# Gated pooling and state-space mixer with residuals, normalisation and squared-ReLU MLP

A Trainium2 kernel in Tile, and a series of changes to it. Each change is traced through the code, then its result is given.

The kernel processes 384 tokens, 256 prompt and 128 sample, through a pooling branch and a convolution and state-space branch, merges them under sigmoid gates, and applies an output projection and an MLP. Each large fp32 product is three fp32r matmuls over a high and a low part, made by ScalarE and VectorE and accumulated in PSUM. Before the MLP, `early_turn` and `late_turn` transpose blocks of `x1` into `ss` PSUM tiles, of which six can live at once, and `hi` and `lo` split them into `xs2`. Meanwhile `prod` accumulates the first two up-projection tiles, `ups[0]` and `ups[1]`, in one bank each, prompt columns `0:TP` separately from sample columns `TP:T` for the low values of `k`. Tile's semaphores order producers and consumers, and the chains through `last[0]`, `ca[0]` and `cd[0]` fix the issue order of the instructions they link on TensorE, ScalarE and VectorE.

## The inputs

The reference program's inputs, by name, type and shape:

~~~text
x_prompt: float32 [1, 256, 2048]
x_sample: float32 [8, 16, 2048]
state_pool: float32 [1, 8, 15, 2048]
state_conv: float32 [1, 8, 3, 6144]
state_ssm: float32 [1, 8, 64, 64, 128]
w_in: float32 [1, 2048, 16448]
pool_w: float32 [1, 4, 512, 512]
pool_scale: float32 [1, 2048]
conv_w: float32 [1, 4, 6144]
conv_b: float32 [1, 6144]
dt_bias: float32 [1, 64]
a_log: float32 [1, 64]
d_skip: float32 [1, 64]
ssd_norm: float32 [1, 4096]
w_pool_proj: float32 [1, 2048, 2048]
w_ssd_proj: float32 [1, 4096, 2048]
w_out: float32 [1, 2048, 2048]
g_mix_pre: float32 [1, 2048]
g_mix_post: float32 [1, 2048]
w_up: float32 [1, 2048, 8192]
w_down: float32 [1, 8192, 2048]
g_mlp_pre: float32 [1, 2048]
g_mlp_post: float32 [1, 2048]
~~~

## The kernel

This version passes the check below. Parts that the changes do not touch are left out, as marked.

~~~python
from contextlib import ExitStack, nullcontext
import concourse.bass as bass
import concourse.tile as tile
from concourse import mybir
F32 = mybir.dt.float32
F32R = mybir.dt.float32r
I32 = mybir.dt.int32
AF = mybir.ActivationFunctionType
ALU = mybir.AluOpType
PSUM = bass.MemoryType.PSUM
DRAM = bass.MemoryType.DRAM
P = 128
T = 384
TP = 256
NB = 8
TS_ = 16
DM = 2048
KD = DM // P
G = 8
NH = 64
EPS = 1e-6
WINDOWS = (2, 4, 8, 16)
MAGIC = 1597463007.0
NWARM = 8
C_IDENT, C_ONES, C_MASK, C_CM, C_BM = 0, 128, 256, 768, 1024
C_RC, C_SCAN, C_END = 1032, 1096, 1504
V_GPRE, V_GMLP, V_PSC, V_CW, V_CB, V_NRM, V_DSK, V_DTB, V_ALOG, V_END = 0, 16, 32, 48, 240, 288, 320, 352, 353, 384
def build(ctx, tc, io):
    nc = tc.nc
    v, s, te, gp, sy = nc.vector, nc.scalar, nc.tensor, nc.gpsimd, nc.sync
    consts = ctx.enter_context(tc.tile_pool(name="consts", bufs=1))
    wpool = ctx.enter_context(tc.tile_pool(name="wpool", bufs=3))
    psm = ctx.enter_context(tc.tile_pool(name="psm", bufs=2, space=PSUM))
    pss = ctx.enter_context(tc.tile_pool(name="pss", bufs=6, space=PSUM))
    dram = ctx.enter_context(tc.tile_pool(name="dram", bufs=1, space=DRAM))
    cst = consts.tile([P, C_END], F32, name="cst")
    onesr = consts.tile([P, P], F32R, name="onesr")
    vec = consts.tile([P, V_END], F32, name="vec")
    ident = cst[:, C_IDENT : C_IDENT + P]
    ones = cst[:, C_ONES : C_ONES + P]
    def mmtile(name):
        return psm.tile([P, 512], F32, tag="mm", name=name)
    def sstile(name):
        return pss.tile([P, 512], F32, tag="ss", name=name)
    def behind(ins):
        return nullcontext() if ins is None else tc.issue_after(ins.ins)
    def wfetch(src, name):
        w = wpool.tile([P, 1024], F32, tag="w", name=f"w_{name}")
        sy.dma_start(w, src)
        return w, name
    def wsplit(f):
        w, name = f
        h = wpool.tile([P, 1024], F32R, tag="wh", name=f"wh_{name}")
        l = wpool.tile([P, 1024], F32R, tag="wl", name=f"wl_{name}")
        s.activation(h, w, AF.Copy)
        v.tensor_tensor(l, w, h.bitcast(F32), ALU.subtract)
        return h, l
    def wload(src, name):
        return wsplit(wfetch(src, name))
    def mm3(out, wh, wl, xh, xl, first, last, **how):
        te.matmul(out, wh, xh, start=first, stop=False, **how)
        te.matmul(out, wh, xl, start=False, stop=False, **how)
        return te.matmul(out, wl, xh, start=False, stop=last, **how)
# ... lines 64 to 66 left out
    def half(o, q, wl_, rhs):
        h, l = wl_
        with behind(last[0] if chain[0] else None):
            for k in range(8):
                i = q * 8 + k
                c = slice(k * P, k * P + P)
                ins = mm3(o, h[:, c], l[:, c], rhs[i][0], rhs[i][1], i == 0, i == len(rhs) - 1)
        last[0] = ins
    queue, ready = [], []
    def take(src, name):
        if not queue and not ready:
            return wload(src, name)
        while queue and len(ready) < 3:
            ready.append((queue[0][1], wload(*queue.pop(0))))
        got, hl = ready.pop(0)
        assert got == name, (got, name)
        return hl
    def proj(units, rhs, name):
        o = bank[0](f"pj_{name}")[:, :T]
        for q, src in enumerate(units):
            half(o, q, take(src, f"{name}_{q}"), rhs)
        return o
    def moving(o, units, lhs, tail, done, pool=None, own=0, hook=None, mid=None):
        nk = 2 * len(units)
        n = len(units)
        def mm(b, wh, wl, k, k2):
            t = slice(b * P, b * P + P)
            c = slice(k2 * 512, k2 * 512 + 512)
            mh, ml = lhs[k][0][:, t], lhs[k][1][:, t]
            te.matmul(o[b], mh, wh[:, c], start=k == 0, stop=False)
            te.matmul(o[b], mh, wl[:, c], start=False, stop=False)
            last[0] = te.matmul(o[b], ml, wh[:, c], start=False, stop=k == nk - 1)
        for kp in range(n - tail):
            wh, wl = take(*units[kp])
            with behind(last[0] if chain[0] else None):
                for k2 in range(2):
                    for b in range(3):
                        mm(b, wh, wl, kp * 2 + k2, k2)
            if hook and kp in hook:
                hook[kp]()
        w = [wload(*units[kp]) for kp in range(n - tail, n - own)]
        for kp in range(n - own, n):
            f, name = wfetch(*units[kp])
            h = pool.tile([P, 1024], F32R, name=f"eh_{name}")
            l = pool.tile([P, 1024], F32R, name=f"el_{name}")
# ... lines 112 to 114 left out
        for b in range(3):
            for i, (wh, wl) in enumerate(w):
                if mid and (b, i) in mid:
                    mid[b, i]()
                with behind(last[0] if mid else None):
# ... lines 120 to 122 left out
    def three(name):
        return [sstile(f"{name}_{b}") for b in range(3)]
    def newton(y, a, hm):
        v.tensor_scalar(y.bitcast(I32), hm.bitcast(I32), -0.5, MAGIC - 2.0**22 - 2.0**30, ALU.mult, ALU.add)
        for _ in range(3):
            v.tensor_tensor(a, y, y, ALU.mult)
            v.tensor_tensor(a, a, hm, ALU.mult)
            v.scalar_tensor_tensor(out=y, in0=a, scalar=1.5, in1=y, op0=ALU.add, op1=ALU.mult)
        return y
    def norm_bc(pool, sumsq, n, name, after=None):
        h = pool.tile([P, T], F32R, tag="nr", name=f"nh_{name}", bufs=2)
        l = pool.tile([P, T], F32R, tag="nr", name=f"nl_{name}", bufs=2)
# ... lines 135 to 137 left out
        with behind(after):
            te.matmul(o, onesr, h, start=True, stop=False)
            te.matmul(o, onesr, l, start=False, stop=True)
        hm = sumsq
        v.tensor_scalar(hm, o, -0.5 / n, -0.5 * EPS, ALU.mult, ALU.add)
        a = pool.tile([P, T], F32, tag="nr", name=f"na_{name}", bufs=2)
        y = pool.tile([P, T], F32, tag="nr", name=f"ny_{name}", bufs=2)
        return newton(y, a, hm)
    a_scr = [dram.tile([P, T], F32, name=f"a_scr{i}") for i in range(32)]
    ma_scr = [dram.tile([P, 3, 512], F32, name=f"ma_scr{i}") for i in range(4)]
    gb_scr = [dram.tile([P, 3, 512], F32, name=f"gb_scr{i}") for i in range(4)]
    b_scr = [dram.tile([P, 2, P], F32, name=f"b_scr{i}") for i in range(G)]
    x_scr = [dram.tile([P, 2, 2, P], F32, name=f"x_scr{i}") for i in range(16)]
    cum_scr = dram.tile([NH, T], F32, name="cum_scr")
    dec_scr = dram.tile([NH, NB], F32, name="dec_scr")
    win = io["w_in"]
    def in_units(i):
        return [win[i - 4, 0], win[i - 4, 1]]
    main = ExitStack()
    small = main.enter_context(tc.tile_pool(name="small", bufs=1, side="right"))
    xgp = main.enter_context(tc.tile_pool(name="xgp", bufs=1, side="right"))
    rstd = small.tile([P, T], F32, name="rstd")
    yx = small.tile([P, 56], F32, name="yx")[:, :3]
    xg, xr = [], []
    pha = ExitStack()
    pa = pha.enter_context(tc.tile_pool(name="pha", bufs=2, reuse_waits="tile"))
    warm = pa.tile([P, 512], mybir.dt.bfloat16, name="warm", bufs=1)
# ... lines 165 to 167 left out
    for _ in range(NWARM):
        te.matmul(wt, warm[:, :P], warm, start=True, stop=True)
    x0 = pa.tile([P, KD + T], F32, name="x0g", bufs=1)
    sy.dma_start(x0, io["x0g"])
    xr.append(x0[:, KD:])
    eu, xs3 = {}, []
    def eload(k, n):
        w = wpool.tile([P, 1024], F32, tag="w", name=f"w_e{k}")[:, : n * T]
        sy.dma_start(w.rearrange("p (k n) -> p k n", k=n), io["w_e"][k : k + n].rearrange("k p n -> p k n"))
        eu[k] = w, n
    def xload(k):
        x = pa.tile([P, T], F32, name=f"x{k}", bufs=1)
        sy.dma_start(x, io["xT"][k])
        xr.append(x)
    def tload(b):
        x = pa.tile([P, DM], F32, name=f"xt{b}", bufs=1)
        sy.dma_start(x, io["x_tok"][b])
        xs3.append(x)
# ... lines 186 to 200 left out
    def xsplit(k):
        x = xr[k]
        h = xgp.tile([P, T], F32R, name=f"xgh{k}")
        l = xgp.tile([P, T], F32R, name=f"xgl{k}")
        g1 = x0[:, k : k + 1]
        s.activation(h, x, AF.Copy, scale=g1)
        v.scalar_tensor_tensor(out=l, in0=x, scalar=g1, in1=h.bitcast(F32), op0=ALU.mult, op1=ALU.subtract)
        xg.append((h, l))
    early = [sstile(f"pj_p{n}")[:, :T] for n in range(3)]
    turn = [None]
    def esplit(k):
        w, n = eu[k]
        h = wpool.tile([P, 1024], F32R, tag="wh", name=f"wh_e{k}")[:, : n * T]
        l = wpool.tile([P, 1024], F32R, tag="wl", name=f"wl_e{k}")[:, : n * T]
        if k == 0:
            v.tensor_copy(h, w)
        else:
            turn[0] = s.activation(h, w, AF.Copy)
        v.tensor_tensor(l, w, h.bitcast(F32), ALU.subtract)
        return h, l
    def eprod(k, j, hl):
        h, l = hl
        col = lambda n: slice(j * T + n * P, j * T + n * P + P)
        xh, xl = xg[k]
        if k == 0:
            for a, b in ((h, xh), (h, xl), (l, xh)):
                for n in range(3):
                    te.matmul(early[n], a[:, col(n)], b, start=a is h and b is xh, stop=False)
            return
        for n in range(3):
            last[0] = mm3(early[n], h[:, col(n)], l[:, col(n)], xh, xl, False, k == KD - 1)
    sx, hx, ax = (pa.tile([P, 3], F32, name=f"{n}x", bufs=1) for n in ("s", "h", "a"))
    def square(b, ins):
        with behind(ins):
            s.activation(xs3[b], xs3[b], AF.Square, accum_out=sx[:, b : b + 1])
# ... lines 236 to 252 left out
    dgh = pa.tile([P, 3, P], F32R, name="dgh", bufs=1)
    dgl = pa.tile([P, 3, P], F32R, name="dgl", bufs=1)
# ... lines 255 to 262 left out
    bc = sstile("bc_x")[:, :T]
    te.matmul(bc, onesr, dgh.rearrange("p b t -> p (b t)"), start=True, stop=False)
    te.matmul(bc, onesr, dgl.rearrange("p b t -> p (b t)"), start=False, stop=True)
    s.copy(rstd, bc)
    pha.close()
    tok = small.tile([P, 11, NH], F32, name="tok")
    decb = small.tile([P, NH, NB], F32, name="decb")
    with tc.tile_pool(name="phc", bufs=1, reuse_waits="tile") as pc, tc.tile_pool(name="phc2", bufs=2, reuse_waits="tile") as pc2:
        pst = pc.tile([P, KD, NB, 15], F32, name="pst")
        gp.dma_start(pst, io["state_pool"])
        bufs = []
        for i in range(2):
            b = pc.tile([P, 640], F32, name=f"pbuf{i}")[:, :519]
            gp.memset(b[:, :15], 0.0)
            bufs.append(b)
        A = [
            (pc.tile([P, T], F32R, name=f"ah{n}"), pc.tile([P, T], F32R, name=f"al{n}")) for n in range(KD)
        ]
        dd = [[None] * 4 for _ in range(4)]
        def pool_tile(gi, k4):
# ... lines 283 to 287 left out
            sv = bf[:, 271:].rearrange("p (b t) -> p b t", b=NB)
            v.tensor_tensor(pv, ps[:, :TP], rstd[:, :TP], ALU.mult)
            v.tensor_tensor(
                sv[:, :, 15:],
                ps[:, TP:].rearrange("p (b t) -> p b t", b=NB),
                rstd[:, TP:].rearrange("p (b t) -> p b t", b=NB),
                ALU.mult,
            )
            s.copy(sv[:, :, :15], pst[:, k])
            stg = pc2.tile([P, 9, 15], F32, tag="stg", name=f"pstg{k}")
# ... lines 298 to 301 left out
            while sh < w:
                nx = pc2.tile([P, 519], F32, tag="win", name=f"win{k}_{sh}")
                lo = 2 * sh - 1
                v.tensor_tensor(nx[:, lo:], cur[:, lo:], cur[:, lo - sh : 519 - sh], ALU.add)
                cur, sh = nx, sh * 2
            d = pc2.tile([P, T], F32, tag="d", name=f"d{k}")
            v.scalar_tensor_tensor(
                out=d[:, :TP], in0=cur[:, 15:271], scalar=1.0 / w, in1=pv, op0=ALU.mult, op1=ALU.subtract
            )
            v.scalar_tensor_tensor(
                out=d[:, TP:].rearrange("p (b t) -> p b t", b=NB),
                in0=cur[:, 271:].rearrange("p (b t) -> p b t", b=NB)[:, :, 15:],
                scalar=1.0 / w,
# ... lines 315 to 321 left out
            h = pc.tile([P, T], F32R, tag=f"dh{k4}", name=f"dh{k}", bufs=1)
            l = pc.tile([P, T], F32R, tag=f"dl{k4}", name=f"dl{k}", bufs=1)
# ... lines 324 to 326 left out
        def pool_map(gi, after=None):
            for hf in range(2):
                h, l = wload(io["pool_w"][gi, hf], f"pw{gi}_{hf}")
                for n2 in range(2):
                    n = gi * 4 + hf * 2 + n2
                    o = sstile(f"pw{n}")[:, :T]
                    with behind(after):
                        for k in range(4):
                            c = slice((n2 * 4 + k) * P, (n2 * 4 + k + 1) * P)
                            mm3(o, h[:, c], l[:, c], dd[gi][k][0], dd[gi][k][1], k == 0, k == 3)
                    ah, al = A[n]
# ... lines 338 to 342 left out
        def gate_a(nb):
            o = three(f"pj_ga{nb}")
            sg = pc2.tile([P, 3, 512], F32, tag="sg", name=f"sg{nb}", bufs=1)
            def done(b):
                s.activation(sg[:, b], o[b], AF.Sigmoid, scale=yx[:, b : b + 1])
            moving(o, [(io["w_ga"][nb, kp], f"ga{nb}_{kp}") for kp in range(8)], xg, 0, done)
            return sg
        def pool_out(nb, sg):
            o = three(f"pj_pp{nb}")
            def done(b):
                v.tensor_tensor(sg[:, b], o[b], sg[:, b], ALU.mult)
                gp.dma_start(ma_scr[nb][:, b], sg[:, b])
            moving(o, [(io["w_pp"][nb, kp], f"pp{nb}_{kp}") for kp in range(8)], A, 0, done)
        def dt_phase(pb):
            ps = mmtile("pj_dt")[:, :T]
            for q in range(2):
                w = wpool.tile([P, 1024], F32, tag="w", name=f"w_dt{q}")
                hl = wpool.tile([P, 8, 2, NH], F32R, tag="wh", name=f"wh_dt{q}")
# ... lines 361 to 368 left out
            n64 = lambda nm: pb.tile([NH, T], F32, name=nm)
# ... lines 370 to 372 left out
            nA = pb.tile([NH, 1], F32, name="nA")
# ... lines 374 to 395 left out
            tot = pb.tile([NH, 1], F32, name="tot")
            v.tensor_tensor(tot, cum[:, 127:128], cum[:, 255:256], ALU.add)
            v.tensor_scalar(nb[:, :P], cum[:, :P], cum[:, 127:128], -1.0, ALU.subtract, ALU.mult)
            v.tensor_scalar(we[:, :P], cum[:, :P], tot, -1.0, ALU.subtract, ALU.mult)
            v.tensor_scalar(we[:, P:TP], cum[:, P:TP], cum[:, 255:256], -1.0, ALU.subtract, ALU.mult)
            cs = cum[:, TP:].rearrange("h (b t) -> h b t", b=NB)
            last = cs[:, :, TS_ - 1 : TS_]
            v.tensor_tensor(
                we[:, TP:].rearrange("h (b t) -> h b t", b=NB), last.to_broadcast([NH, NB, TS_]), cs, ALU.subtract
            )
            s.activation(we, we, AF.Exp)
            v.tensor_tensor(dtw, dt, we, ALU.mult)
            s.activation(nb[:, TP:], cum[:, TP:], AF.Exp)
            dec = pb.tile([NH, NB], F32, name="dec")
            s.activation(dec, last.squeeze(2), AF.Exp)
            sy.dma_start(dec_scr, dec)
            sy.dma_start(decb, dec_scr.partition_broadcast(P))
            srcs = [cum[:, i * P : i * P + P] for i in range(3)] + [dt[:, i * P : i * P + P] for i in range(3)]
            srcs += [dtw[:, i * P : i * P + P] for i in range(3)] + [nb[:, :P], nb[:, TP:]]
            return srcs
        def dt_turn(srcs):
            for r in range(2):
                part = srcs[r * 8 : r * 8 + 8]
                o = sstile(f"tk{r}")
                for i, a in enumerate(part):
                    te.transpose(o[:, i * NH : i * NH + NH], a, ident[:NH, :NH])
                v.tensor_copy(
                    tok[:, r * 8 : r * 8 + len(part), :].rearrange("p a h -> p (a h)"), o[:, : len(part) * NH]
                )
        for gi in range(4):
            for k4 in range(4):
                pool_tile(gi, k4)
                if gi and k4 == 0:
                    if gi == 1:
                        sg = gate_a(0)
# ... lines 431 to 439 left out
    def gate_b(nb, pool, tag, hook=None):
        o = three(f"pj_gb{nb}")
        n = NB * 256 if tag == "hs" else 1536
        t = pool.tile([P, n], F32, tag=tag, name=f"gbt{nb}")[:, :1536].rearrange("p (b n) -> p b n", b=3)
        def done(b):
            s.activation(t[:, b], o[b], AF.Sigmoid, scale=yx[:, b : b + 1])
            gp.dma_start(gb_scr[nb][:, b], t[:, b])
        moving(o, [(io["w_gb"][nb, kp], f"gb{nb}_{kp}") for kp in range(8)], xg, 0, done, hook=hook)
    with tc.tile_pool(name="phd", bufs=2, reuse_waits="tile") as pd, tc.tile_pool(
        name="phd1", bufs=1, reuse_waits="tile"
    ) as pd1:
        cst_ = pd1.tile([P, 48, 9, 3], F32, name="cstate")
        gp.dma_start(cst_, io["state_conv"])
        cbuf = []
        for i in range(3):
            b = pd1.tile([P, 24, 19], F32, name=f"cbuf{i}")
# ... lines 456 to 458 left out
        for i in range(2):
            bst.append(pd1.tile([P, 4, P], F32R, name=f"bst{i}"))
        seg = lambda a: a.rearrange("p (b t) -> p b t", b=24)
        ncv = [0]
        def conv_in(ui, c):
            ps = proj(in_units(ui), xg, f"x{c}")
            b = cbuf[ncv[0] % 3]
            ncv[0] += 1
            v.tensor_tensor(b[:, :, 3:], seg(ps), seg(rstd), ALU.mult)
            s.copy(b[:, 16:, :3], cst_[:, c, 1:])
            s.copy(b[:, 1:16, :3], b[:, 0:15, 16:])
            s.copy(cst_[:, c], b[:, 15:, 16:])
            return b
        def taps(b, c, tag, nb):
            a = pd.tile([P, T], F32, tag="cacc", name=f"cacc{c}")
            w = lambda j: vec[:, V_CW + c * 4 + j : V_CW + c * 4 + j + 1]
            s.activation(seg(a), b[:, :, 0:16], AF.Copy, scale=w(0))
            for j in range(1, 4):
                v.scalar_tensor_tensor(
                    out=seg(a), in0=b[:, :, j : j + 16], scalar=w(j), in1=seg(a), op0=ALU.mult, op1=ALU.add
                )
            o = pd.tile([P, T], F32, tag=tag, name=f"xs{c}", bufs=nb)
            s.activation(o, a, AF.Silu, bias=vec[:, V_CB + c : V_CB + c + 1])
            return o
        def conv(ui, c, tag, nb):
            return taps(conv_in(ui, c), c, tag, nb)
        def lump(fn):
            with behind(last[0]):
                last[0] = fn()
        class Pair:
            pass
        def pload(S):
            S.hs = pd.tile([P, NB, 2 * P], F32, tag="hs", name=f"hs{S.nm}")
            sy.dma_start(S.hs, io["ssm"][S.qd])
        def cload(S):
            S.cbcs = []
            for q in range(2):
                cbc = pd.tile([P, 2, T], F32, tag="cbc", name=f"cbc{S.nm}_{q}")
                sy.dma_start(cbc, cum_scr[S.h0 + q * 2 : S.h0 + q * 2 + 2, :].partition_broadcast(P))
                S.cbcs.append(cbc)
        def t_trB(D):
            D.tr = sstile(f"trB{D.g}")
            for b in range(3):
                i = te.transpose(D.tr[:, b * P : b * P + P], D.BT[:, b * P : b * P + P], ident)
            return i
        def t_cb(D):
            D.cb = sstile(f"cb{D.g}")
            for sb, t0, c0, n in ((0, 0, 0, 256), (1, P, 256, P), (2, TP, T, P)):
                i = te.matmul(
                    D.cb[:, c0 : c0 + n], D.BT[:, sb * P : sb * P + P], D.CT[:, t0 : t0 + n], start=True, stop=True
                )
            return i
        def t_trx(S):
            S.trs = []
            for j in S.js:
                tr = sstile(f"trx{S.g}_{j}")
                for b in range(3):
                    i = te.transpose(tr[:, b * P : b * P + P], S.D.xs[j][:, b * P : b * P + P], ident)
                S.trs.append(tr[:, :T].rearrange("p (b h q) -> p b h q", b=3, h=2))
            return i
        def t_yi(S):
            S.yi = S.py[:, 256:]
            for c in range(4):
                for r in range(2):
                    i = te.matmul(
                        S.yi[c * 32 : c * 32 + 32, :],
                        S.D.Cm[:, r, c * 32 : c * 32 + 32],
                        S.hs[:, 2 * c + r, :],
                        start=r == 0,
                        stop=r == 1,
                    )
            return i
        def t_yT(S):
            S.Ys = []
            for q in range(2):
                Y = sstile(f"Y{S.nm}_{q}")
                i = te.transpose(Y[:, TP:T], S.yis[:, q], ident)
                S.Ys.append(Y)
            return i
        def t_Y(S):
            for q, Y in enumerate(S.Ys):
                for sb, e0, c0, n in ((0, 0, 0, TP), (1, TP, P, P), (2, T, TP, P)):
                    for c in range(4):
                        i = te.matmul(
# ... lines 543 to 546 left out
                            stop=sb > 0,
                            skip_group_check=True,
                        )
            return i
        def t_pp(S, py):
            S.pp = py[:, :256]
            for q in range(2):
                for b in range(2):
                    for c in range(4):
                        c4 = slice(c * 32, c * 32 + 32)
                        i = te.matmul(
                            S.pp[c4, q * P : q * P + P],
# ... lines 559 to 564 left out
        def bside(D):
            D.Bk = pd.tile([P, 2, P], F32, tag="Bk", name=f"Bk{D.g}")
            s.copy(D.Bk.rearrange("p b n -> p (b n)"), D.tr[:, :TP])
            Bhl = pd.tile([P, 2, P], F32R, tag="Bhl", name=f"Bhl{D.g}", bufs=1)
            s.activation(Bhl[:, 0, :], D.tr[:, TP:T], AF.Copy)
            v.tensor_tensor(Bhl[:, 1, :], D.tr[:, TP:T], Bhl[:, 0, :].bitcast(F32), ALU.subtract)
            bscr = b_scr[D.g]
            sy.dma_start(bscr, Bhl.bitcast(F32))
# ... lines 573 to 579 left out
        def cside(D):
            D.Cm = pd.tile([P, 2, P], F32, tag="Cm", name=f"Cm{D.g}")
            v.tensor_tensor(
                D.Cm,
                D.CT[:, TP:].unsqueeze(1).to_broadcast([P, 2, P]),
                cst[:, C_CM : C_CM + 256].rearrange("p (a t) -> p a t", a=2),
                ALU.mult,
            )
        def mside(D):
            D.cbm = pd.tile([P, 512], F32, tag="cbm", name=f"cbm{D.g}")
            v.tensor_tensor(D.cbm, D.cb, cst[:, C_MASK : C_MASK + 512], ALU.mult)
        def xside(S):
            S.xdt = pd.tile([P, 2, 3, P], F32, tag="xdt", name=f"xdt{S.nm}")
            S.xdw = pd.tile([P, 2, 3, P], F32, tag="xdw", name=f"xdw{S.nm}")
# ... lines 594 to 601 left out
            S.yis = pd.tile([P, 2, P], F32, tag="yis", name=f"yis{S.nm}", bufs=1)
# ... lines 603 to 608 left out
            xhl = pd.tile([P, 2, 2, P], F32R, tag="xhl", name=f"xhl{S.nm}", bufs=1)
# ... lines 610 to 613 left out
            S.xst = pd.tile([P, 4, 2 * P], F32R, tag="xst", name=f"xst{S.nm}", bufs=1)
# ... lines 615 to 620 left out
        def eside(S, q):
            if q == 0:
                S.E = pd.tile([P, 4, 512], F32, tag="E", name=f"E{S.nm}", bufs=1)
            for hh in (q * 2, q * 2 + 1):
                ch = S.cbcs[q][:, hh % 2]
                s.activation(S.E[:, hh, P:TP], ch[:, P:TP], AF.Exp, bias=tok[:, 9, S.h0 + hh : S.h0 + hh + 1])
                for b, e0 in enumerate((0, TP, T)):
                    s.activation(
                        S.E[:, hh, e0 : e0 + P],
# ... lines 630 to 635 left out
            s.activation(Eq[:, :, :P], Eq[:, :, :P], AF.Exp, scale=-1.0)
            s.activation(Eq[:, :, TP:], Eq[:, :, TP:], AF.Exp, scale=-1.0)
            v.tensor_tensor(Eq, Eq, S.D.cbm.unsqueeze(1).to_broadcast([P, 2, 512]), ALU.mult)
        def dside(S):
            v.tensor_tensor(
                S.hs.rearrange("p b (h q) -> p b h q", h=4),
                S.hs.rearrange("p b (h q) -> p b h q", h=4),
                decb[:, S.h0 : S.h0 + 4, :].rearrange("p h b -> p b h").unsqueeze(3).to_broadcast([P, NB, 4, 64]),
                ALU.mult,
            )
        def state(S):
            def t_su():
                hs = S.hs.rearrange("p (r h) n -> p h r n", h=2)
                for r2 in (0, 2):
                    su = [sstile(f"su{S.nm}_{r2}_{h}") for h in range(2)]
                    for r in range(2):
                        for h in range(2):
                            t = slice(h * 64, h * 64 + 64)
                            i = te.matmul(
                                su[h][:, r * 256 : r * 256 + 256],
                                S.D.bs[t, r2 + r, :],
                                S.xst[t, r2 + r, :],
                                start=True,
                                stop=True,
                            )
                    for h in range(2):
# ... lines 662 to 666 left out
        def final(S):
            D, g = S.D, S.g
            pe = pd.tile([P, 2, P], F32, tag="pe", name=f"pe{S.nm}", bufs=1)
# ... lines 670 to 672 left out
            if S.jp == 0:
                D.ssum = pd.tile([P, T], F32, tag="ssum", name=f"ssum{g}", bufs=1)
            for q, j in enumerate(S.js):
# ... lines 676 to 687 left out
                else:
                    qs = pd.tile([P, T], F32, tag="ysq", name=f"ysq{g}_{j}", bufs=1)
                    s.activation(qs, z, AF.Square)
                    gp.tensor_tensor(D.ssum, D.ssum, qs, ALU.add)
        def finish(D):
            bc = norm_bc(pd, D.ssum, 512, f"g{D.g}", last[0])
            for j in range(4):
                i = D.g * 4 + j
                z = D.zs[j]
                v.scalar_tensor_tensor(
                    out=z, in0=z, scalar=vec[:, V_NRM + i : V_NRM + i + 1], in1=bc, op0=ALU.mult, op1=ALU.mult
                )
                gp.dma_start(a_scr[i], z)
        def pair(D, jp):
            S = Pair()
            S.D, S.g, S.jp, S.js = D, D.g, jp, (jp * 2, jp * 2 + 1)
            S.nm, S.qd = f"{D.g}_{jp}", D.g * 2 + jp
            S.h0 = S.qd * 4
            return S
        chain[0] = True
        for g in range(G):
            cs = [32 + g, 40 + g] + [g * 4 + j for j in range(4)]
# ... lines 710 to 713 left out
        for g in range(G + 1):
# ... lines 715 to 729 left out
            D = Pair()
# ... lines 731 to 747 left out
            S = D.p[0]
# ... lines 749 to 767 left out
            def zproj(j):
                ps = proj(in_units(u0 + 6 + j), xg, f"z{g}_{j}")
                z = pd.tile([P, T], F32, tag="zs", name=f"zs{g}_{j}", bufs=7)
                v.tensor_tensor(z, ps, rstd, ALU.mult)
                s.activation(z, z, AF.Silu)
                D.zs.append(z)
# ... lines 774 to 796 left out
    def merge():
        for i in range(4):
# ... lines 799 to 803 left out
            h = mp.tile([P, T], F32R, name=f"mh{n}")
            l = mp.tile([P, T], F32R, name=f"ml{n}")
# ... lines 806 to 808 left out
        if len(ms_) == KD:
            mp.tile([P, 120], F32, name="pad_m")
    mpool = ExitStack()
    with ExitStack() as phe:
        pe1 = phe.enter_context(tc.tile_pool(name="phe", bufs=1, reuse_waits="tile"))
        pe2 = phe.enter_context(tc.tile_pool(name="phe2", bufs=3, reuse_waits="tile"))
        pe4 = phe.enter_context(tc.tile_pool(name="phe4", bufs=1, reuse_waits="tile"))
        ab = []
        def aload():
            for i in (len(ab), len(ab) + 1):
                a = pe2.tile([P, T], F32, tag="ar", name=f"ar{i}")
                sy.dma_start(a, a_scr[i])
                h = pe1.tile([P, T], F32R, name=f"abh{i}")
                l = pe1.tile([P, T], F32R, name=f"abl{i}")
                s.activation(h, a, AF.Copy)
                v.tensor_tensor(l, a, h.bitcast(F32), ALU.subtract)
                ab.append((h, l))
# ... lines 826 to 829 left out
        mp = mpool.enter_context(tc.tile_pool(name="mp", bufs=1, side="right", reuse_waits="tile"))
        for nb in range(4):
            ma = mp.tile([P, 3, 512], F32, tag="mar", name=f"mar{nb}", bufs=1)
            gb = pe4.tile([P, 1536], F32, tag="gbt", name=f"gbr{nb}").rearrange("p (b n) -> p b n", b=3)
# ... lines 834 to 836 left out
            def done(b):
                v.tensor_tensor(gb[:, b], o[b], gb[:, b], ALU.mult)
                v.tensor_tensor(ma[:, b], ma[:, b], gb[:, b], ALU.add)
            moving(o, [(io["w_ssd"][nb, kp], f"sp{nb}_{kp}") for kp in range(16)], ab, 0, done, hook={3: merge} if nb else None)
            mtok[0] = ma
    res = ctx.enter_context(tc.tile_pool(name="res", bufs=1, reuse_waits="tile"))
    x1 = res.tile([P, 3, DM], F32, name="x1")
    r2 = res.tile([P, T], F32, name="r2")
    root = [None, None]
    def postnorm(pool, st, b, name, doubled=False):
        pre, ms, rt, y = (pool.tile([P, 1], F32, tag=f"n{i}", name=f"n{i}_{name}{b}", bufs=3) for i in range(4))
# ... lines 848 to 859 left out
        return y
    blk = lambda i: slice(i * 512, i * 512 + 512)
    for b in range(3):
        sy.dma_start(x1[:, b, :], io["x_tok"][b])
    NE = 4
    pg0 = ctx.enter_context(tc.tile_pool(name="pg0", bufs=1, reuse_waits="tile"))
    xs2 = []
    def xtiles(pool, n):
        for _ in range(n):
            k = len(xs2)
            xs2.append((pool.tile([P, T], F32R, name=f"x1h{k}"), pool.tile([P, T], F32R, name=f"x1l{k}")))
    xtiles(pg0, NE)
    with tc.tile_pool(name="phf", bufs=1, side="right", reuse_waits="tile") as pf, tc.tile_pool(
        name="phf2", bufs=2, side="right", reuse_waits="tile"
    ) as pf2:
        hm = pf.tile([P, 3, DM], F32, name="hm")
        st = pf.tile([P, 3, 4], F32, name="st1")
        st2 = pf.tile([P, 3, 4], F32, name="st2")
        phk = ExitStack()
        pk = phk.enter_context(tc.tile_pool(name="phk", bufs=1, reuse_waits="tile"))
        ys = [None] * 3
        ca, cd = [None], [None]
        def act(fn):
            with behind(ca[0]):
                ca[0] = fn()
        def dve(fn):
            with behind(cd[0]):
                cd[0] = fn()
        def residual(b, i):
            xb = x1[:, b, blk(i)]
            dve(
                lambda: v.scalar_tensor_tensor(
                    out=xb, in0=hm[:, b, blk(i)], scalar=ys[b], in1=xb, op0=ALU.mult, op1=ALU.add
                )
            )
        def square(b, i):
            q = pf2.tile([P, 512], F32, tag="q", name=f"q2_{b}_{i}", bufs=1)
            act(lambda: s.activation(q, x1[:, b, blk(i)], AF.Square, accum_out=st2[:, b, i : i + 1]))
        A, L = [], []
        def turn(o, blocks, ks):
            with behind(last[0]):
                j = 0
                for k in ks:
                    for b in blocks:
                        i = te.transpose(o[:, j * P : j * P + P], x1[:, b, k * P : k * P + P], ident)
                        j += 1
            last[0] = i
        def early_turn():
            j = len(A)
            A.append(sstile(f"trm{j}"))
            turn(A[j], (0, 1), (2 * j, 2 * j + 1))
        def late_turn():
            i = len(L)
            L.append(sstile(f"trl{i}"))
            turn(L[i], (2,), range(4 * i, 4 * i + 4))
        def part(k, late):
            i = k % 4 if late else k % 2
            o = L[k // 4] if late else A[k // 2]
            t = slice(TP, T) if late else slice(0, TP)
            n = P if late else TP
            g1 = vec[:, V_GMLP + k : V_GMLP + k + 1]
            return o[:, i * n : i * n + n], xs2[k][0][:, t], xs2[k][1][:, t], g1
        def hi(ks, late):
            for k in ks:
                src, h, l, g1 = part(k, late)
                act(lambda: s.activation(h, src, AF.Copy, scale=g1))
        def lo(ks, late):
            for k in ks:
                src, h, l, g1 = part(k, late)
                dve(
                    lambda: v.scalar_tensor_tensor(
                        out=l, in0=src, scalar=g1, in1=h.bitcast(F32), op0=ALU.mult, op1=ALU.subtract
                    )
                )
        def first_turns():
            early_turn()
            early_turn()
            hi(range(4), False)
            lo(range(4), False)
        for nb in range(4):
            gpo = pf2.tile([P, 512], F32, tag="gpo", name=f"gpo{nb}", bufs=1)
# ... lines 941 to 943 left out
            def scaled(b, nb, o, gpo):
                return v.tensor_tensor(hm[:, b, blk(nb)], o[b], gpo, ALU.mult)
            def done(b):
                q = pf2.tile([P, 512], F32, tag="q", name=f"q1_{nb}_{b}", bufs=1)
                sq = lambda: s.activation(q, o[b], AF.Square, accum_out=st[:, b, nb : nb + 1])
                if nb < 3:
                    sq()
                    scaled(b, nb, o, gpo)
                    return
                act(sq)
                with behind(ca[0]), behind(cd[0]):
                    ys[b] = postnorm(pf2, st, b, "n1", doubled=True)
                ca[0], cd[0] = root[0], root[1]
                if b == 2:
                    return
                for i in range(3):
                    residual(b, i)
                dve(lambda: scaled(b, nb, o, gpo))
                residual(b, 3)
                if b == 1:
                    square(0, 0)
                    square(0, 1)
            moving(
                o,
                [(io["w_out"][nb, kp], f"wo{nb}_{kp}") for kp in range(8)],
                ms_,
                5 if nb == 3 else 0,
                done,
                pk,
                5 if nb == 3 else 0,
                None if nb else {3: merge},
                {(2, 3): first_turns} if nb == 3 else None,
            )
        phk.close()
        pga = ctx.enter_context(tc.tile_pool(name="pga", bufs=1, reuse_waits="tile"))
        xtiles(pga, KD - NE)
        ups = [mmtile(f"pj_up{n}")[:, :T] for n in range(2)]
        uw = [wload(io["w_up"][n, q], f"up{n}_{q}") for n, q in ((0, 0), (1, 0), (0, 1))]
        chain[0] = True
        front, back = slice(0, TP), slice(TP, T)
        def prod(ns, ks, t=slice(0, T)):
            with behind(last[0]):
                for k in ks:
                    for n in ns:
                        w = uw[n + k // 8 * 2]
                        c = slice(k % 8 * P, k % 8 * P + P)
                        ins = mm3(
                            ups[n][:, t],
                            w[0][:, c],
                            w[1][:, c],
                            xs2[k][0][:, t],
                            xs2[k][1][:, t],
                            k == 0 and t is not back,
                            k == KD - 1,
                            skip_group_check=True,
                        )
            last[0] = ins
        def chained(src, name):
            w, _ = wfetch(src, name)
            h = wpool.tile([P, 1024], F32R, tag="wh", name=f"wh_{name}")
            l = wpool.tile([P, 1024], F32R, tag="wl", name=f"wl_{name}")
            act(lambda: s.activation(h, w, AF.Copy))
            dve(lambda: v.tensor_tensor(l, w, h.bitcast(F32), ALU.subtract))
            return h, l
        early_turn()
        early_turn()
        residual(2, 0)
        hi((4, 5, 6, 7), False)
        lo((4, 5), False)
        prod((0, 1), range(4), front)
        dve(lambda: scaled(2, 3, o, gpo))
        late_turn()
        square(0, 2)
        hi(range(4), True)
        prod((0, 1), (4, 5), front)
        lo(range(4), True)
        residual(2, 1)
        lo((6, 7), False)
        residual(2, 2)
        residual(2, 3)
        prod((0, 1), range(4), back)
        square(0, 3)
        early_turn()
        late_turn()
        square(1, 0)
        square(1, 1)
        prod((0, 1), (6, 7), front)
        hi((8, 9), False)
        hi(range(4, 8), True)
        lo((8, 9), False)
        lo(range(4, 8), True)
        early_turn()
        late_turn()
        prod((0, 1), range(4, 8), back)
        for ks in ((10, 11),):
            hi(ks, False)
            lo(ks, False)
        hi(range(8, 12), True)
        lo(range(8, 12), True)
        early_turn()
        early_turn()
        late_turn()
        prod((0,), range(8, 12))
        hi(range(12, 16), False)
        lo(range(12, 16), False)
        hi(range(12, 16), True)
        lo(range(12, 16), True)
        prod((0,), range(12, 16))
        uw.append(chained(io["w_up"][1, 1], "up1_1"))
        prod((1,), range(8, KD))
        chain[0] = False
        for b, i in ((1, 2), (1, 3), (2, 0), (2, 1), (2, 2), (2, 3)):
            square(b, i)
        u20 = chained(io["w_up"][2, 0], "up2_0")
        dgh = pf.tile([P, 3, P], F32R, name="dgh2")
        dgl = pf.tile([P, 3, P], F32R, name="dgl2")
        with behind(cd[0]):
            for b in range(3):
                y = postnorm(pf2, st2, b, "n2")
                v.tensor_scalar(dgh[:, b, :], ident, y, None, ALU.mult)
                v.scalar_tensor_tensor(
                    out=dgl[:, b, :], in0=ident, scalar=y, in1=dgh[:, b, :].bitcast(F32), op0=ALU.mult, op1=ALU.subtract
                )
        ups.append(sstile("pj_up2")[:, :T])
        half(ups[2], 0, u20, xs2)
        bc = sstile("bc2")[:, :T]
        with behind(last[0]):
            te.matmul(bc, onesr, dgh.rearrange("p b t -> p (b t)"), start=True, stop=False)
            last[0] = te.matmul(bc, onesr, dgl.rearrange("p b t -> p (b t)"), start=False, stop=True)
        with behind(last[0]):
            half(ups[2], 1, wload(io["w_up"][2, 1], "up2_1"), xs2)
        s.copy(r2, bc)
    mpool.close()
    with tc.tile_pool(name="phg", bufs=1, reuse_waits="tile") as pg, tc.tile_pool(
        name="phg2", bufs=2, reuse_waits="tile"
    ) as pg2:
        hacc = pg.tile([P, 3, DM], F32, name="hacc")
        gpo = pg.tile([P, DM], F32, name="gpo2")
        gp.dma_start(gpo, io["g_mlp_post"].partition_broadcast(P))
        s.activation(gpo, gpo, AF.Copy, scale=-0.5)
        st3 = pg.tile([P, 3, 4], F32, name="st3")
        pg.tile([P, 112], F32, name="pad_e")
        NC = 8
        for c8 in range(NC):
            hh = []
            for f8 in range(8):
                f = c8 * 8 + f8
                ps = ups[f] if f < 3 else proj([io["w_up"][f, 0], io["w_up"][f, 1]], xs2, f"up{f}")
                t = pg2.tile([P, T], F32, tag="t", name=f"ht{f}")
                v.scalar_tensor_tensor(out=t, in0=ps, scalar=0.0, in1=r2, op0=ALU.max, op1=ALU.mult)
                s.activation(t, t, AF.Square)
                h = pg2.tile([P, T], F32R, tag=f"hh{f8}", name=f"hh{f}", bufs=1)
                l = pg2.tile([P, T], F32R, tag=f"hl{f8}", name=f"hl{f}", bufs=1)
                s.activation(h, t, AF.Copy)
                v.tensor_tensor(l, t, h.bitcast(F32), ALU.subtract)
                hh.append((h, l))
            for nb in range(4):
                o = [sstile(f"wd{c8}_{nb}_{b}") for b in range(3)]
                def done(b):
# ... lines 1103 to 1109 left out
                    q = pg2.tile([P, 512], F32, tag="q3", name=f"q3_{nb}_{b}")
# ... lines 1111 to 1114 left out
                    if b == 0:
                        pg.tile([P, 128], F32, name="pad_z")
                    z3 = pg.tile([P, 512], F32, name=f"z3_{b}")
                    v.tensor_tensor(z3, dst, gpo[:, blk(nb)], ALU.mult)
                    y = postnorm(pg2, st3, b, "n3", doubled=True)
                    for i in range(4):
                        z = z3 if i == 3 else hacc[:, b, blk(i)]
# ... lines 1122 to 1125 left out
                moving(
                    o,
                    [(io["w_down"][c8, nb, kp], f"wd{c8}_{nb}_{kp}") for kp in range(4)],
                    hh,
                    4 if c8 == NC - 1 and nb == 3 else 0,
                    done,
                    pg,
                    1 if c8 == NC - 1 and nb == 3 else 0,
                )
def _consts(np):
# ... lines 1136 to 1153 left out
    m[0] = m[P] = 0.0
    m[TP::TS_] = 0.0
    c[:, C_SCAN : C_SCAN + T] = m
    return c
def _tiles(np, w, cols):
    kt = w.shape[0] // P
    return np.stack([w[:, c : c + P].reshape(kt // 8, 8, P, P).transpose(0, 2, 1, 3).reshape(kt // 8, P, 1024) for c in cols])
def _moving(np, w):
    r, c = w.shape
    return np.ascontiguousarray(w.reshape(r // 256, 2, P, c // 512, 512).transpose(3, 0, 2, 1, 4)).reshape(c // 512, r // 256, P, 1024)
def kernel(**inputs):
# ... lines 1165 to 1170 left out
    for g in range(G):
        cols += [6144 + 4096 + g * P, 6144 + 5120 + g * P]
        cols += [6144 + (g * 4 + j) * P for j in range(4)]
        cols += [2048 + (g * 4 + j) * P for j in range(4)]
    xcat = np.concatenate([a["x_prompt"].reshape(TP, DM), a["x_sample"].reshape(P, DM)])
    chan = lambda x: x.reshape(-1, P).T
    vec = np.zeros((P, V_END), np.float32)
# ... lines 1178 to 1225 left out
    io = {k: nc.dram_tensor(k, x.shape, F32, kind="ExternalInput").ap() for k, x in d.items()}
    for k, shp in outs.items():
        io[k] = nc.dram_tensor(k, shp, F32, kind="ExternalOutput").ap()
# ... lines 1229 to 1236 left out
    return (
        c(y[:TP].reshape(1, TP, DM)),
        c(y[TP:].reshape(NB, TS_, DM)),
        c(npool[:1].reshape(1, 1, 15, DM)),
        c(nconv[:1].reshape(1, 1, 3, 6144)),
# ... lines 1242 to 1247 left out
~~~

## The check

Each version is built for the chip and then run in the instruction-level simulator with its race detector on. The run must end, and the outputs must be finite and agree with the reference within bounds. A version can fail by a data race (a PSUM bank conflict among them), a semaphore race, a deadlock, NaN or inf, wrong values, a read of memory that it has not written, or a refusal by the build. The simulator fills memory that was never written with NaN and refuses most reads of bytes that still belong to an earlier tile. Tile gives a tile its slot at its first write; tiles of one tag take their slots in the order in which the code first writes them, while other ready work may be reordered; a deadlock over slots is found when the kernel is built.

## Change 1, to the kernel above

~~~diff
--- before.py
+++ after.py
@@ -1043,6 +1043,11 @@
         early_turn()
         early_turn()
         late_turn()
+        prod((0, 1), range(4, 8), back)
+        hi((10, 11), False)
+        lo((10, 11), False)
+        hi(range(8, 12), True)
+        lo(range(8, 12), True)
         prod((0,), range(8, 12))
         hi(range(12, 16), False)
         lo(range(12, 16), False)
~~~

The change adds a second `prod((0, 1), range(4, 8), back)`, with the `hi` and `lo` calls that follow it, after the last three turns and keeps the originals. Two things are to be checked: whether `A[5]` and `L[2]` still hold their transposes when `hi` and `lo` read them after those turns, and whether each `k` enters columns `TP:T` of `ups[0]` and `ups[1]` exactly once.

`A[5]` holds the prompt transposes for k of 10 and 11, and `L[2]` the sample transposes for 8 to 11. The added `hi` and `lo` calls keep both live past the last three turns. When `L[3]` is first written, the transposes still to be read are `A[5]`, `L[2]`, `A[6]` and `A[7]`; `L[3]` makes five tiles on six `ss` slots. Both therefore keep their data, and the repeated calls rewrite the same values into `xs2`.

Columns `TP:T` receive k 0 to 3 from `prod((0, 1), range(4), back)`, k 4 to 7 from the original back call, k 4 to 7 from the added one, and k 8 to 15 from the full-width calls. That is 20 entries for 16 values of `k`.

Start is false for every k above 0, and these columns' written-bits are set, so the second pass adds (the Trainium skill, "PSUM — Partial Sum Buffer"). The sums for k 4 to 7 count twice in both tiles. `ups[f]` is read for `f < 3`, so the sample tokens, returned from `y[TP:]`, come out wrong.

Verdict: it gives wrong values.

Result: the version gave wrong values.

~~~text
output 0 (1, 256, 2048): relative error 1.850e-06 (under 2e-2 is asked for); farthest at (0, 193, 1022): 4.9777374267578125 for 4.977756023406982
output 1 (8, 16, 2048): relative error 9.047e-02 (under 2e-2 is asked for); farthest at (1, 7, 1789): -1.6748532056808472 for -2.551697254180908
output 2 (1, 1, 15, 2048): relative error 8.891e-07 (under 2e-2 is asked for); farthest at (0, 0, 2, 1617): -3.381192684173584 for -3.3811838626861572
output 3 (1, 1, 3, 6144): relative error 8.368e-07 (under 2e-2 is asked for); farthest at (0, 0, 1, 3645): -2.3138396739959717 for -2.313847303390503
output 4 (1, 1, 64, 64, 128): relative error 5.231e-06 (under 2e-2 is asked for); farthest at (0, 0, 40, 57, 56): 1.771047830581665 for 1.771065354347229
[cut]
~~~

## Change 2, to the kernel above

~~~diff
--- before.py
+++ after.py
@@ -1034,15 +1034,14 @@
         lo(range(4, 8), True)
         early_turn()
         late_turn()
-        prod((0, 1), range(4, 8), back)
-        for ks in ((10, 11),):
-            hi(ks, False)
-            lo(ks, False)
-        hi(range(8, 12), True)
-        lo(range(8, 12), True)
         early_turn()
         early_turn()
         late_turn()
+        prod((0, 1), range(4, 8), back)
+        hi((10, 11), False)
+        lo((10, 11), False)
+        hi(range(8, 12), True)
+        lo(range(8, 12), True)
         prod((0,), range(8, 12))
         hi(range(12, 16), False)
         lo(range(12, 16), False)
~~~

The change moves two `early_turn()` calls and one `late_turn()` ahead of the back-half `prod` over `range(4, 8)` and the `hi`/`lo` calls for `A[5]` and `L[2]`. Two things are to be checked: whether the six `ss` slots can hold every tile still to be read when `L[3]` is first written, and whether all `x1` blocks those turns transpose have received their `residual` by then.

Before the moved turns, `hi` and `lo` have been issued for every transpose earlier than `A[5]` and `L[2]`: k 0 to 9 from `A[0]` to `A[4]`, and k 0 to 7 of the sample block from `L[0]` and `L[1]`. The last printed reader of `o`, `dve(lambda: scaled(2, 3, o, gpo))`, is also earlier. At the first write of `L[3]`, the tiles still to be read are `A[5]`, `L[2]`, `A[6]` and `A[7]`. With `L[3]` that makes five on six slots. The reads that free older slots wait only on work issued before the moved turns, never on the `prod` that now follows, so no circle of waits forms.

`A[6]` and `A[7]` transpose k 12 to 15 of token blocks 0 and 1, which is columns 1536 to 2047, or `blk(3)`. `done` issues `residual(b, 3)` for both. `L[3]` takes the same columns of block 2, and `residual(2, 3)` stands before `prod((0, 1), range(4), back)`. Tile makes each transpose wait for those writes.

The back `prod` over 4 to 7 still finds its operands split, and each k is still added once.

Verdict: it passes the check.

Result: the version passed the check.

## Change 3, on top of change 2

~~~diff
--- before.py
+++ after.py
@@ -993,7 +993,7 @@
                             w[1][:, c],
                             xs2[k][0][:, t],
                             xs2[k][1][:, t],
-                            k == 0 and t is not back,
+                            k == 0,
                             k == KD - 1,
                             skip_group_check=True,
                         )
~~~

The change drops `and t is not back` from the start argument in `prod`, so every `k == 0` product begins with start set, in either column range. Two things are to be checked: whether the back-half `k == 0` products replace nothing already summed in columns `TP:T`, and whether `prod((0, 1), (6, 7), front)` still adds to the earlier front sums in the same banks of `ups[0]` and `ups[1]`.

`prod((0, 1), range(4), back)` is the first call that writes columns `TP:T`; the front calls before it cover k 0 to 5 in columns `0:TP` only. Its `k == 0` product overwrites columns that hold no sum, and k 1 to 3 add to it. No later call reaches k of 0, so the back columns collect all 16 entries and the first place holds.

`ups[0]` and `ups[1]` are each the first `T` columns of a [P, 512] fp32 tile, 2048 bytes a partition, one bank. The Trainium skill, "PSUM — Partial Sum Buffer", states that a starting matmul clears the written-bits of the whole bank over the quadrants it writes, leaving the data. The back product writes all 128 partitions, so the bits of columns `0:TP` are cleared as well.

The next write there is the first matmul of k 6 in `prod((0, 1), (6, 7), front)`, with start false. It meets clear bits and overwrites. The sums for k 0 to 5, 768 of 2048 input features, are lost in both tiles. Columns `0:TP` are the prompt tokens, so the output taken from `y[:TP]` is wrong.

Verdict: it gives wrong values.

Result: the version gave wrong values.

~~~text
output 0 (1, 256, 2048): relative error 6.793e-02 (under 2e-2 is asked for); farthest at (0, 123, 999): -1.278098225593567 for -1.9757096767425537
output 1 (8, 16, 2048): relative error 1.826e-06 (under 2e-2 is asked for); farthest at (4, 11, 830): -1.0772957801818848 for -1.0772783756256104
output 2 (1, 1, 15, 2048): relative error 8.891e-07 (under 2e-2 is asked for); farthest at (0, 0, 2, 1617): -3.381192684173584 for -3.3811838626861572
output 3 (1, 1, 3, 6144): relative error 8.368e-07 (under 2e-2 is asked for); farthest at (0, 0, 1, 3645): -2.3138396739959717 for -2.313847303390503
output 4 (1, 1, 64, 64, 128): relative error 5.231e-06 (under 2e-2 is asked for); farthest at (0, 0, 40, 57, 56): 1.771047830581665 for 1.771065354347229
[cut]
~~~
